# A change to a kernel

A Trainium2 kernel in raw Bass. Each change is traced through the code before it is run; then its result is given, and at the end why.

## The inputs

From the reference program:

~~~python
D_MODEL = 1024
BATCH = 1
SEQ = 256
DEPTH = 2
DEC_BATCH = 8
DEC_SEQ = 8
PAST_LEN = 2048
PAGE_SIZE = 128
D_MIX = D_MODEL
D_ATTN = D_MIX // 2
D_HG = D_MIX // 4
D_CONV = D_MIX - D_ATTN - D_HG
HEAD_DIM = 64
N_HEADS = D_ATTN // HEAD_DIM
N_KV_HEADS = 2
D_KV = N_KV_HEADS * HEAD_DIM
WINDOW = 128
ROPE_THETA = 10000.0
HG_DV = 64
HG_HEADS = D_HG // HG_DV
HG_DK = 64
D_FORGET = HG_HEADS * HG_DK
HG_CHUNK = 64
CONV_WIDTH = 3
D_IN = D_ATTN + 2 * D_KV + 2 * D_FORGET + 2 * D_HG + 3 * D_CONV
D_FF = 2816
FFN_RES_WEIGHT = 0.5
N_SUB = 3
RMS_EPS = 1e-6
NEG_BIG = -1e30
kernel_name = 'hymba_hgrn2_swa_conv_macaron_step'
F32 = jnp.float32
_drawn_inputs = setup_inputs
def setup_inputs(seed: int = 0) -> dict:
    key = jax.random.key(seed)
    ks = jax.random.split(key, 24)
    def nrm(k, shape, s):
        return jax.random.normal(k, shape, F32) * s
    win_buf = min(WINDOW, PAST_LEN)
    return {
        'x_prompt': nrm(ks[0], (BATCH, SEQ, D_MODEL), 1.0),
        'x_sample': nrm(ks[1], (DEC_BATCH, DEC_SEQ, D_MODEL), 1.0),
        'cache_k_win': nrm(ks[2], (DEPTH, DEC_BATCH, win_buf, N_KV_HEADS, HEAD_DIM), 1.0),
        'cache_v_win': nrm(ks[3], (DEPTH, DEC_BATCH, win_buf, N_KV_HEADS, HEAD_DIM), 1.0),
        'state_hgrn': nrm(ks[4], (DEPTH, DEC_BATCH, HG_HEADS, HG_DK, HG_DV), 0.5),
        'state_conv': nrm(ks[5], (DEPTH, DEC_BATCH, CONV_WIDTH - 1, D_CONV), 1.0),
        'c_prompt': nrm(ks[6], (BATCH, D_MODEL), 1.0),
        'c_sample': nrm(ks[7], (DEC_BATCH, D_MODEL), 1.0),
        'ada_w': nrm(ks[8], (DEPTH, D_MODEL, N_SUB * 3 * D_MODEL), 0.5 * D_MODEL ** -0.5),
        'ada_b': nrm(ks[9], (DEPTH, N_SUB * 3 * D_MODEL), 0.01),
        'norm_pre': 1.0 + nrm(ks[10], (DEPTH, N_SUB, D_MODEL), 0.05),
        'norm_post': 1.0 + nrm(ks[11], (DEPTH, N_SUB, D_MODEL), 0.05),
        'ffn_w_in': nrm(ks[12], (DEPTH, 2, D_MODEL, 2 * D_FF), D_MODEL ** -0.5),
        'ffn_w_out': nrm(ks[13], (DEPTH, 2, D_FF, D_MODEL), D_FF ** -0.5),
        'mix_w_in': nrm(ks[14], (DEPTH, D_MODEL, D_IN), D_MODEL ** -0.5),
        'mix_w_out': nrm(ks[15], (DEPTH, D_MIX, D_MODEL), D_MIX ** -0.5),
        'attn_sinks': nrm(ks[16], (DEPTH, N_HEADS), 0.5),
        'hgrn_lower_bounds': nrm(ks[17], (DEPTH, D_FORGET), 0.5),
        'hgrn_gnorm': 1.0 + nrm(ks[18], (DEPTH, HG_DV), 0.05),
        'conv_w': nrm(ks[19], (DEPTH, CONV_WIDTH, D_CONV), CONV_WIDTH ** -0.5),
    }
def setup_inputs(seed=0):
    import zlib
    import numpy as np
    out = dict(_drawn_inputs(seed))
    spreads = {}
    factors = {}
    for name, (base, spread) in spreads.items():
        noise = np.random.default_rng([zlib.crc32(name.encode()), seed]).standard_normal(out[name].shape)
        drawn = base * np.exp(spread * noise) if base else spread * noise
        out[name] = __import__('jax').numpy.asarray(drawn.astype(out[name].dtype))
    for name, factor in factors.items():
        out[name] = (out[name] * factor).astype(out[name].dtype)
    return out
~~~

## The kernel

This version passes the check below. Parts that the changes do not touch are left out, as marked.

~~~python
from contextlib import ExitStack
import numpy as np
import concourse.bass as bass
from concourse import mybir
F32 = mybir.dt.float32
F32R = mybir.dt.float32r
ACT = mybir.ActivationFunctionType
ALU = mybir.AluOpType
AX = mybir.AxisListType
P = 128
D = 1024
KT = D // P
DEPTH = 2
TP, NB, TS = 256, 8, 8
T = TP + NB * TS
NS = 1 + NB
DFF = 2816
FT = DFF // P
# ... lines 19 to 26 left out
IT_IN, IT_OUT, IT_MI, IT_MO = 11, 4, 5, 2
W_IN, W_OUT = KT * 256, (FT // 2) * 256
# ... lines 29 to 31 left out
OFF_MO = OFF_MI + IT_MI
OFF_F1I = OFF_MO + IT_MO
OFF_F1O = OFF_F1I + IT_IN
# ... lines 35 to 41 stand in the diff
DIAG = -1
# ... lines 43 to 57 left out
ACT_CHAIN = 7
# ... lines 59 to 65 stand in the diff
    i = np.arange(P)
# ... lines 67 to 102 left out
def trunk(nc, A, O):
    ctx = ExitStack()
    with ctx:
# ... lines 106 to 109 left out
        x = sb("x", [P, KT, T])
        y = sb("y", [P, KT, T])
        sq = sb("sq", [P, KT, T])
        hmh = sb("hmh", [P, KT, T], F32R)
        hml = sb("hml", [P, KT, T], F32R)
# ... lines 115 to 126 left out
        cT = sb("cT", [P, KT, 32])
# ... lines 128 to 145 left out
        PS = ctx.enter_context(nc.psum_tensor("PS", [P, 8, 512], F32))
# ... lines 147 to 187 left out
        s_first = [sem(f"s_first{i}") for i in range(START)]
# ... lines 189 to 191 left out
        s_used = [sem(f"s_used{i}") for i in (0, 1)]
# ... lines 193 to 232 left out
        ev = {}
        for n in ("e f g b d0 e0 z0 ends eb kh0 kh itp it ktp kt gr am ds dss obk oev osq ost orr og oh "
                  "vm dsm s0n rot qk vtp vt sc scd ex exn pt ptd pv pvd ss ssd sex sexn spt sptd spv spvd "
                  "cv cst mixl kvo exd at lbd lbe gs sc0 ob sn rp ssd2 sd ebq dec").split():
# ... lines 237 to 253 left out
        def by_seq(t, k0):
            return t[:, k0:k0 + KT, 1:NS].unsqueeze(3).to_broadcast([P, KT, NB, TS])
# ... lines 256 to 261 left out
        def _(sp):
# ... lines 263 to 267 left out
            for u in range(START):
                if u == START - 1:
                    sp.wait_ge(s_part, 2)
                sp.dma_start(first[u], ADA[(DEPTH - 1) * UNITS + U_C + 4 + u]).then_inc(s_first[u], 16)
# ... lines 272 to 279 left out
            def unit(l, u):
                conditioning(START + l * UNITS + u, ADA[l * UNITS + u])
            def ffn_in(l, f, off, uoff):
                def both(it):
                    for slot in (0, 1):
                        weights(l * ITS + off + it, slot, WIN_[(l * 2 + f) * 2 * IT_IN + it * 2 + slot], W_IN)
                both(0)
# ... lines 287 to 295 stand in the diff
                        unit(l, uoff + 1 + it)
            def ffn_out(l, f, off, uoff):
                with sp.Fori(0, IT_OUT) as it:
                    for slot in (0, 1):
                        weights(l * ITS + off + it, slot, WOUT[(l * 2 + f) * 2 * IT_OUT + it * 2 + slot], W_OUT)
                    if uoff is not None:
                        unit(l, uoff + it)
            with sp.Fori(0, DEPTH) as l:
                ffn_in(l, 0, OFF_F0I, U_A)
                ffn_out(l, 0, OFF_F0O, U_B)
                for it in range(IT_MI):
                    for slot in (0, 1):
                        weights(l * ITS + OFF_MI + it, slot, MIN_[l * 2 * IT_MI + it * 2 + slot], W_IN)
                    if it == 0:
                        unit(l, U_B + 4)
                        unit(l, U_B + 5)
                    unit(l, U_B + 6 + it)
                    if it == 0:
                        sp.wait_ge(s_used[1], l * ITS + OFF_MI + 1)
                        sp.dma_start(kc[:, :, 0:WIN], A["k"][l]).then_inc(s_cache, 16)
                        sp.dma_start(vc[:], A["v"][l]).then_inc(s_cache, 16)
                        sp.dma_start(s0[:], A["s"][l]).then_inc(s_cache, 16)
# ... lines 318 to 327 stand in the diff
                sp.wait_ge(s_x, KT * 3 * DEPTH + k + 2)
                sp.dma_start(O["x"][:, k:k + 2, :], x[:, k:k + 2, :]).then_inc(s_out, 16)
            sp.wait_ge(s_out, 16 * (KT // 2 + 7 * DEPTH))
            sp.wait_ge(s_st, 32 * DEPTH)
        @block.tensor
        def _(pe):
            mm = nc.tensor.matmul
            def mm3(out, slot, col, rhi, rlo, first, last):
                hi, lo = WHI[:, slot, col:col + P], WLO[:, slot, col:col + P]
                mm(out, hi, rhi, start=first, stop=False)
                mm(out, hi, rlo, start=False, stop=False)
                return mm(out, lo, rhi, start=False, stop=last)
            def partial(u, src=None):
                if src is None:
                    pe.wait_ge(s_ada[0], 16 * (u - START + 1))
                    pe.wait_ge(s_ada[1], 16 * (u - START + 1))
                    src = first[6]
                else:
                    pe.wait_ge(s_first[u], 16)
                pe.wait_ge(s_adp, u + 1)
                for i in (0, 1):
                    for j in range(4):
                        k = 2 * j + i
                        last = mm(PS[32 * j:32 * j + 32, 6, 0:256], cT[:, k, :], src[:, k * 256:(k + 1) * 256],
                                  start=(i == 0), stop=(i == 1))
                last.then_inc(s_part, 1)
            def summed(u):
                pe.wait_ge(s_adp, u + 2)
                pe.wait_ge(s_mod, u + 1)
                for i in (0, 1):
                    last = mm(PS[:, 7, 16 * i:16 * i + NS], adp[:, i * P:(i + 1) * P], sel, start=True, stop=True)
                last.then_inc(s_adt, 1)
            def split_ready(slot, g):
                pe.wait_ge(s_hi[slot], g + 2)
                pe.wait_ge(s_lo[slot], g + 2)
            def pair(slot, bank, norm=None, hook=None):
                if norm is not None:
                    pe.wait_ge(s_hls, norm + 1)
                for t in (0, 1):
                    for k in range(KT):
                        if norm is not None and t == 0:
                            pe.wait_ge(s_hml, KT * norm + k + 1)
                        last = mm3(PS[:, bank + t, 0:T], slot, k * 256 + t * P, hmh[:, k, :], hml[:, k, :],
                                   k == 0, k == KT - 1)
                        if hook:
                            hook(t * KT + k)
                last.then_inc(s_used[slot], 1)
            def x_stats(n):
                for k in range(SUMMED):
                    pe.wait_ge(s_sqx, KT * n + k + 1)
# ... lines 378 to 383 left out
            def ffn_in(l, f, off, uoff):
                if uoff is not None:
                    u0 = START + l * UNITS + uoff
                    partial(u0)
                def body(it, n=None):
                    g = l * ITS + off + it
# ... lines 390 to 405 stand in the diff
                    body(it)
                if uoff is not None:
                    summed(u0 + IT_IN)
            def ffn_out(l, f, off, uoff):
                pe.wait_ge(s_hl, (2 * l + f) * IT_IN + (FT // 2 + 1) // 2 + 1)
                hold(pe)
                with pe.Fori(0, IT_OUT) as it:
                    g = l * ITS + off + it
                    if uoff is not None:
                        partial(START + l * UNITS + uoff + it)
                    pe.wait_ge(s_sqp, 4 * (3 * l + 2 * f) + it + 1)
                    for slot in (0, 1):
                        split_ready(slot, g)
                        if slot:
                            pe.wait_ge(s_hl, (2 * l + f + 1) * IT_IN + 1)
                        for t in (0, 1):
                            for i in range(FT // 2):
                                k = slot * (FT // 2) + i
                                last = mm3(PS[:, 4 + t, 0:T], slot, i * 256 + t * P, hh[:, k, :], hl[:, k, :],
                                           k == 0, k == FT - 1)
                        last.then_inc(s_used[slot], 1)
                    if uoff is not None:
                        summed(START + l * UNITS + uoff + it)
            def turn(src, bank, done):
                for t in range(3):
                    for a in (0, 1):
                        w = P if t < 2 else NB * TS
# ... lines 433 to 444 stand in the diff
                last.then_inc(ev["rot"], 1)
# ... lines 446 to 450 left out
            def mixer(l):
# ... lines 452 to 459 left out
                for a in (0, 1):
                    for cp in range(3):
# ... lines 462 to 479 left out
                        if n == 2:
                            pe.wait_ge(ev["kt"], l + 1)
                            hold(pe)
                            for c2 in (0, 1):
                                for b in (0, 1):
                                    for c in (0, 1):
                                        rows = slice(64 * c, 64 * c + 64)
                                        last = mm(PS[:, 4 + c, c2 * 256 + b * P:c2 * 256 + (b + 1) * P],
                                                  ktok[rows, c2, b * P:(b + 1) * P], vtok[rows, c2, b * P:(b + 1) * P],
# ... lines 489 to 495 stand in the diff
                for t in range(NG):
                    for n in (0, 1):
# ... lines 498 to 505 stand in the diff
                hold(pe)
                for c in range(5):
                    rows = slice(64 * (c % 2), 64 * (c % 2) + 64)
                    for a in (0, 1):
# ... lines 510 to 515 left out
                        for e in (0, 1):
                            last = mm(PS[64 * e:64 * e + 64, 4 + c % 2, col:col + CH],
# ... lines 518 to 524 stand in the diff
                for a in (0, 1):
# ... lines 526 to 545 left out
                for a in (0, 1):
                    for e in (0, 1):
                        h = 2 * a + e
# ... lines 549 to 555 stand in the diff
                for b in range(NB):
# ... lines 557 to 566 left out
                for n in (0, 1):
# ... lines 568 to 574 stand in the diff
                for n in (0, 1):
# ... lines 576 to 580 left out
                for s in range(4):
                    kb, n = s // 2, s % 2
                    for t in range(NG):
# ... lines 584 to 590 stand in the diff
                    for kb in (0, 1):
# ... lines 592 to 595 left out
                for n in (0, 1):
                    for g in (0, 1):
                        c0 = (2 * n + g) * P
# ... lines 599 to 605 stand in the diff
                    rows = slice(64 * n, 64 * n + 64)
# ... lines 607 to 615 left out
            for u in range(START):
                partial(u, first[u])
                if u:
                    summed(u - 1)
            summed(START - 1)
            with pe.Fori(0, DEPTH) as l:
                ffn_in(l, 0, OFF_F0I, U_A)
                ffn_out(l, 0, OFF_F0O, U_B)
                y_stats(3 * l, 0)
                partial(START + l * UNITS + U_B + 4)
                x_stats(3 * l + 1)
                summed(START + l * UNITS + U_B + 4)
                partial(START + l * UNITS + U_B + 5)
                for it in range(IT_MI):
                    g = l * ITS + OFF_MI + it
                    split_ready(0, g)
                    pe.wait_ge(s_za, 5 * l + it + 1)
                    pair(0, 0, 3 * l + 1 if it == 0 else None)
# ... lines 634 to 646 left out
                    if it == 0:
                        summed(START + l * UNITS + U_B + 5)
                    partial(START + l * UNITS + U_B + 6 + it)
                    split_ready(1, g)
                    pe.wait_ge(s_zd, 5 * l + it + 1)
                    pair(1, 2)
# ... lines 653 to 655 left out
                    summed(START + l * UNITS + U_B + 6 + it)
# ... lines 657 to 680 stand in the diff
        @block.scalar
        def _(act):
            a_ = nc.scalar.activation
            ch = Chain(act, s_ach, ACT_CHAIN)
            def hi_split(slot, g, width):
                act.wait_ge(s_raw[slot], 16 * (g + 1))
                act.wait_ge(s_used[slot], g + 1)
                a_(WHI[:, slot, 0:width], raw[:, slot, 0:width], ACT.Copy).then_inc(s_hi[slot], 1)
            def ada_copy(u):
                act.wait_ge(s_part, u + 2)
                act.wait_ge(s_adt, u + 1)
                a_(adp[:], PS[:, 6, 0:256], ACT.Copy).then_inc(s_adp, 1)
# ... lines 693 to 702 left out
            def x_rms(n):
                act.wait_ge(s_xs, n + 1)
                for k in range(KT):
                    act.wait_ge(s_x, KT * n + k + 1)
                    a_(sq[:, k, :], x[:, k, :], ACT.Square).then_inc(s_sqx, 1)
                rms(5, rst[:], s_r, 1.0 / D, s_xst, n + 1)
            def x_norm(n, m):
                for k in range(KT):
                    act.wait_ge(s_mt, KT * n + k + 1)
                    a_(hmh[:, k, 0:TP], sq[:, k, 0:TP], ACT.Identity, bias=mod[m][:, 8 + k, 0:1]).then_inc(s_hmh, 1)
                    if k == 0:
                        act.wait_ge(s_ms, n + 1)
                        a_(seq(hmh[:]), pre[:], ACT.Copy).then_inc(s_hms, 1)
            def y_norm(n, bank):
                rms(bank, rst2[:], s_pr, 1.0 / D, s_pst, n + 1)
            def squares(out_tiles, bank, pair_):
                act.wait_ge(s_acc, pair_ + 1)
                a_(sq[:, 0:2, :], PS[:, bank:bank + 2, 0:T], ACT.Square).then_inc(s_sqd, 1)
# ... lines 721 to 730 stand in the diff
                    act.wait_ge(s_used[0], g + 2)
                    act.wait_ge(s_uread, i + 1)
                    a_(sg, PS[:, 0:2, 0:T], ACT.Silu).then_inc(s_gread, 1)
                    hi_split(0, g + 1, width)
                    if uoff is not None:
                        ada_copy(u0 + 1 + it)
                    hi_split(1, g + 1, width)
                    act.wait_ge(s_uread, i + 2)
                    a_(hh[:, bass.ds(it * 2, 2), :], hf, ACT.Copy).then_inc(s_hh, 1)
                with act.Fori(0, IT_IN - 1) as it:
                    body(it, W_IN)
                body(IT_IN - 1, W_OUT)
            def ffn_out(l, f, off, uoff, n):
                exp_set()
                def body(it, width, end=False):
                    g = l * ITS + off + it
                    if width:
                        hi_split(0, g + 1, width)
                    if uoff is not None:
                        ada_copy(START + l * UNITS + uoff + it)
                    act.wait_ge(s_used[1], g + 2)
# ... lines 752 to 754 left out
# ... lines 755 to 762 stand in the diff
                    act.wait_ge(ev["f"], l + 1)
                    a_(zf, zf, ACT.Ln).then_inc(ev["g"], 1)
                if it == 2:
                    act.wait_ge(ev["itp"], l + 1)
                    a_(vtok[:, 0:2, :], PS[:, 4, 0:512], ACT.Copy)
                    a_(vtok[0:64, 2, :], PS[0:64, 5, 0:256], ACT.Copy).then_inc(ev["it"], 1)
                    act.wait_ge(ev["d0"], 2 * l + 1)
                    a_(LV[:, 0:3, :], LV[:, 0:3, :], ACT.Exp).then_inc(ev["e0"], 1)
                    a_(eb, bb, ACT.Exp).then_inc(ev["eb"], 1)
                if it == 3:
                    act.wait_ge(ev["d0"], 2 * l + 2)
                    a_(LV[:, 3:6, :], LV[:, 3:6, :], ACT.Exp).then_inc(ev["e0"], 1)
                    act.wait_ge(ev["kh0"], l + 1)
                    a_(zf, zf, ACT.Exp).then_inc(ev["ends"], 1)
                if it == 4:
                    act.wait_ge(ev["vtp"], l + 1)
                    a_(va[:, 0:2, :], PS[:, 5, 0:256], ACT.Copy)
                    a_(va[0:64, 2, :], PS[0:64, 5, 256:384], ACT.Copy).then_inc(ev["vt"], 1)
            def mixer(l):
# ... lines 782 to 789 stand in the diff
# ... lines 790 to 793 left out
# ... lines 794 to 800 stand in the diff
# ... lines 801 to 803 left out
# ... lines 804 to 810 stand in the diff
                for n in (0, 1):
                    for g in (0, 1):
                        i = 16 + 2 * n + g
# ... lines 814 to 833 stand in the diff
# ... lines 834 to 843 left out
            for k in range(KT):
                a_(sq[:, k, :], x[:, k, :], ACT.Square).then_inc(s_sqx, 1)
            for u in range(START):
                ada_copy(u)
# ... lines 848 to 854 left out
            with act.Fori(0, DEPTH) as l:
                ch.base, ch.n = l * ACT_CHAIN, 0
                hi_split(0, l * ITS, W_IN)
                ada_copy(START + l * UNITS + U_A)
                x_norm(3 * l, 2)
                hi_split(1, l * ITS, W_IN)
                ffn_in(l, 0, OFF_F0I, U_A)
                ffn_out(l, 0, OFF_F0O, U_B, 3 * l)
                y_norm(3 * l, 0)
                ada_copy(START + l * UNITS + U_B + 4)
                hi_split(1, l * ITS + OFF_MI, W_IN)
                x_rms(3 * l + 1)
                x_norm(3 * l + 1, 0)
                ada_copy(START + l * UNITS + U_B + 5)
                for it in range(IT_MI):
                    g = l * ITS + OFF_MI + it
                    if 4 * it == Z_G:
                        silu_set()
                    act.wait_ge(s_used[0], g + 2)
                    a_(z[:, 4 * it:4 * it + 2, :], PS[:, 0:2, 0:T],
                       {Z_F: ACT.Exp, Z_G: ACT.Silu}.get(4 * it, ACT.Copy),
# ... lines 876 to 883 stand in the diff
# ... lines 884 to 890 left out
                act.dma_start(O["ks"][l], kc[:, :, TS:WIN + TS]).then_inc(s_out, 16)
# ... lines 892 to 895 left out
                for it in range(IT_MO):
                    g = l * ITS + OFF_MO + it
                    n = 12 * l + 4 + 2 * it
# ... lines 899 to 919 stand in the diff
                assert ch.n == ACT_CHAIN, ch.n
        @block.vector
        def _(dve):
# ... lines 923 to 925 left out
            def lo_split(slot, g, width):
                dve.wait_ge(s_hi[slot], g + 2)
                tt(WLO[:, slot, 0:width], raw[:, slot, 0:width], WHI[:, slot, 0:width].bitcast(F32),
                   ALU.subtract).then_inc(s_lo[slot], 1)
            def mod_out(u, m, j, bias):
                dve.wait_ge(s_adt, u + 2)
                src = PS[:, 7, 0:32].rearrange("p (i s) -> p i s", i=2)[:, :, 0:NS]
                tt(mod[m][:, bass.ds(j, 2), :], src, bias.unsqueeze(2).to_broadcast([P, 2, NS]), ALU.add)\
                    .then_inc(s_mod, 1)
            def ready(u):
                dve.wait_ge(s_mod, u + 2)
            def group_bias(m, j):
                return par[:, bass.ds(R_AB + 24 * m + j, 2)]
            def gate_ready(m, sub, weight):
                g = mod[m][:, 0:KT, :]
                post = par[:, R_POST + KT * sub:R_POST + KT * (sub + 1)]
                ch.link(stt(g, g, weight, post.unsqueeze(2).to_broadcast([P, KT, NS]), ALU.mult, ALU.mult))
            def scale_ready(m, params):
# ... lines 944 to 950 stand in the diff
                        ALU.mult, ALU.mult).then_inc(s_mt, 1)
                def low(k):
                    dve.wait_ge(s_hmh, KT * n + k + 1)
                    dve.wait_ge(s_mt, KT * n + k + 1)
                    stt(hml[:, k, 0:TP], sq[:, k, 0:TP], mod[m][:, 8 + k, 0:1], hmh[:, k, 0:TP].bitcast(F32),
                        ALU.add, ALU.subtract).then_inc(s_hml, 1)
                scaled(0)
                dve.wait_ge(s_pre, 2 * n + 1)
                done = ch.mark(tt(pre[:], pre[:], rst[:, TP:T].rearrange("p (b t) -> p b t", t=TS).unsqueeze(1)
                                  .to_broadcast([P, KT, NB, TS]), ALU.mult))
# ... lines 961 to 966 stand in the diff
                dve.wait_ge(s_ms, n + 1)
                tt(seq(hml[:]), pre[:], seq(hmh[:].bitcast(F32)), ALU.subtract).then_inc(s_hls, 1)
                for k in range(1, KT):
                    if k + 2 < KT:
                        scaled(k + 2)
                    low(k)
            def y_norm(n, m):
# ... lines 974 to 980 left out
                for k in range(KT):
                    if k + 1 < KT:
# ... lines 983 to 985 left out
            def sum_squares(n):
                for i in range(2):
                    dve.wait_ge(s_sqx, KT * n + SUMMED + 2 + i)
# ... lines 989 to 997 left out
            def ffn_in(l, f, off, uoff, m):
                if uoff is not None:
                    u0 = START + l * UNITS + uoff
                def body(it, width):
                    g = l * ITS + off + it
                    i = (2 * l + f) * IT_IN + it
                    lo_split(0, g + 1, width)
                    dve.wait_ge(s_used[1], g + 2)
                    dve.wait_ge(s_gread, i + 2)
                    dve.wait_ge(s_hl, i + 1)
                    tt(hf, sg, PS[:, 2:4, 0:T], ALU.mult).then_inc(s_uread, 1)
                    if uoff is not None:
                        mod_out(u0 + it, m, 2 * it, group_bias(m, 2 * it))
                    lo_split(1, g + 1, width)
                    dve.wait_ge(s_hh, i + 1)
                    dve.wait_ge(s_uread, i + 2)
                    tt(hl[:, bass.ds(it * 2, 2), :], hf, hh[:, bass.ds(it * 2, 2), :].bitcast(F32),
                       ALU.subtract).then_inc(s_hl, 1)
                with dve.Fori(0, IT_IN - 1) as it:
                    body(it, W_IN)
                body(IT_IN - 1, W_OUT)
                if uoff is not None:
                    mod_out(u0 + IT_IN, m, 2 * IT_IN, group_bias(m, 2 * IT_IN))
            def ffn_out(l, f, off, uoff, m, sub, n):
                ready(START + l * UNITS + (U_A if f == 0 else U_C) + 11)
# ... lines 1023 to 1027 left out
                def body(it, width, end=False):
                    g = l * ITS + off + it
                    if width:
                        lo_split(0, g + 1, width)
                    if uoff is not None and not end:
                        mod_out(START + l * UNITS + uoff + it, 1, 2 * it, group_bias(1, 2 * it))
                    add_squares(4 * n + it)
                    if not end:
                        lo_split(1, g + 1, width)
                with dve.Fori(0, IT_OUT - 1) as it:
                    body(it, W_OUT)
                body(IT_OUT - 1, W_IN if uoff is not None else 0, True)
# ... lines 1040 to 1049 stand in the diff
                if it == 0:
# ... lines 1051 to 1067 left out
                if it in (1, 2):
                    s = it - 1
                    for lv in range(3 * s, 3 * s + 3):
                        h = 1 << lv
                        b3 = bb.rearrange("p (n w) -> p n w", w=2 * h)
                        last = tt(LV[:, lv, :].rearrange("p (n w) -> p n w", w=2 * h), b3,
                                  b3[:, :, h - 1:h].to_broadcast([P, 2 * T // (2 * h), 2 * h]), ALU.subtract)
# ... lines 1075 to 1099 left out
            def mixer(l):
                dve.wait_ge(ev["rp"], 3 * l + 3)
                n = 0
                for a in (0, 1):
                    for cp in range(3):
# ... lines 1105 to 1111 left out
                        for e in (0, 1):
                            dve.wait_ge(ev["am"], 12 * l + 2 * n + e + 1)
                            v.tensor_reduce(AT[rows, 2 * a + e, cp, :],
                                            am[rows, e, 0:w * CH].rearrange("p (i t) -> p t i", t=CH),
# ... lines 1116 to 1121 stand in the diff
                              bd.unsqueeze(1).unsqueeze(1).to_broadcast([P, 2, 2, P]), ALU.mult)
# ... lines 1123 to 1131 left out
                v.tensor_copy(SC0[:, :, 128:129], sink)
# ... lines 1133 to 1147 stand in the diff
                    rows = slice(64 * e, 64 * e + 64)
# ... lines 1149 to 1168 left out
                    last = tt(s0[:, a], s0[:, a], PS[:, a, :].rearrange("p (b v) -> p b v", v=64), ALU.add)
# ... lines 1170 to 1176 stand in the diff
                               msks, ALU.mult, ALU.add)
# ... lines 1178 to 1181 left out
                zo, zr = z[:, Z_Q:Z_Q + 2, :], z[:, Z_I:Z_I + 2, :]
# ... lines 1183 to 1189 stand in the diff
                tt(s3, s3, den[:, 16:20].unsqueeze(2).to_broadcast([P, 4, 192]), ALU.mult).then_inc(ev["sexn"], 1)
                dve.wait_ge(ev["oh"], l + 1)
                dve.wait_ge(ev["og"], l + 1)
                tt(hml[:, 4:6, :], zo, hmh[:, 4:6, :].bitcast(F32), ALU.subtract).then_inc(ev["mixl"], 1)
                dve.wait_ge(ev["cst"], l + 1)
                tt(hml[:, 6:8, :], z[:, Z_CC:Z_CC + 2, :], hmh[:, 6:8, :].bitcast(F32),
                   ALU.subtract).then_inc(ev["mixl"], 1)
                for blk in (0, 1):
# ... lines 1198 to 1204 stand in the diff
            dve.wait_ge(s_load, 16 * 4)
# ... lines 1206 to 1209 left out
            tt(lbt[:, 0:DEPTH, :], lb2[:], lbt[:, 2:3, :].to_broadcast([P, DEPTH, 2]), ALU.subtract)\
# ... lines 1211 to 1218 left out
            for d in range(DEPTH):
                if d:
                    ch2.link(tt(lbt[:, 2, :], lbt[:, 2, :], lbt[:, d, :], ALU.add))
                ch2.link(tt(lb2[:, d, :], lbt[:, 2, :], lbt[:, 0, :], ALU.subtract))
            sum_squares(0)
            for u in range(START):
                mod_out(u, 2, 8 + 2 * u, par2[:, DEPTH - 1, R_AB + 56 + 2 * u:R_AB + 58 + 2 * u])
            ready(START - 1)
            scale_ready(2, par2[:, DEPTH - 1, :]).then_inc(ev["gs"], 1)
# ... lines 1228 to 1238 stand in the diff
                y_norm(3 * l, 0)
                sum_squares(3 * l + 1)
                lo_split(1, l * ITS + OFF_MI, W_IN)
                x_norm(3 * l + 1, 0)
# ... lines 1243 to 1248 stand in the diff
                    if it == 3:
# ... lines 1250 to 1252 left out
                    if it == 0:
                        mod_out(START + l * UNITS + U_B + 5, 1, 10, group_bias(1, 10))
                    mod_out(START + l * UNITS + U_B + 6 + it, 1, 12 + 2 * it, group_bias(1, 12 + 2 * it))
# ... lines 1256 to 1262 stand in the diff
                scale_ready(1, par).then_inc(ev["gs"], 1)
                dve.wait_ge(ev["gs"], 3 * l + 3)
                ch.link(v.memset(acc[:], 0.0))
                for it in range(IT_MO):
                    g = l * ITS + OFF_MO + it
# ... lines 1268 to 1287 stand in the diff
                assert ch.n == DVE_CHAIN, ch.n
        @block.gpsimd
        def _(pool):
# ... lines 1291 to 1293 left out
            for s in (*s_hi, *s_lo, *s_used, s_part, s_adp, s_adt, s_mod, s_gread, s_uread, s_hl,
# ... lines 1295 to 1299 left out
            pool.sem_inc(s_x, KT)
            rs2 = rst2[:, TP:T].rearrange("p (b t) -> p b t", t=TS).unsqueeze(1).to_broadcast([P, KT, NB, TS])
# ... lines 1302 to 1339 left out
            with pool.Fori(0, DEPTH) as l:
# ... lines 1341 to 1346 left out
                for t0, n, w in ((0, TP // CH, CH), (TP, NB, TS)):
                    b4 = bb.rearrange("p (a t) -> p a t", a=2)[:, :, t0:t0 + n * w]\
                        .rearrange("p a (n w) -> p a n w", w=w)
                    last = tt(zf[:, :, t0:t0 + n * w].rearrange("p a (n w) -> p a n w", w=w),
                              b4[:, :, :, w - 1:w].to_broadcast([P, 2, n, w]), b4, ALU.subtract)
# ... lines 1352 to 1459 left out
~~~

## The check

Each version is built for the chip and then run in the instruction-level simulator with its race detector on. The run must end, and the outputs must be finite and agree with the reference within bounds. A version can fail by a data race, a semaphore race, a deadlock, NaN or inf, wrong values, a read of memory that it has not written, or a refusal by the build. The simulator fills memory that was never written with NaN and refuses most reads of bytes that still belong to an earlier tile.

## Change 1, to the kernel above

~~~diff
--- before.py
+++ after.py
@@ -35,7 +35,6 @@
 ITS = OFF_F1O + IT_OUT
 START = 8
 UNITS = 36
-U_MIX = 23
 U_A, U_B, U_C = 0, 12, 24
 Z_F, Z_Q, Z_I, Z_K, Z_V, Z_A, Z_CC, Z_CH, Z_G, Z_B = 0, 2, 4, 6, 7, 8, 12, 14, 16, 18
 NZ = 20
@@ -59,7 +58,6 @@
 DVE_CHAIN = 45
 POOL_CHAIN = 13
 SUMMED = 5
-MIXER_UNITS = 13
 SEG = TP + 2 + NB * (TS + 2)
 def constants():
     c = np.zeros((P, NC_), np.float32)
@@ -287,9 +285,6 @@
                 if uoff is not None:
                     unit(l, uoff)
                     unit(l, uoff + 1)
-                else:
-                    for s in range(MIXER_UNITS - 4, MIXER_UNITS):
-                        unit(l, U_MIX + s)
                 with sp.Fori(1, IT_IN) as it:
                     both(it)
                     if uoff is not None:
@@ -318,10 +313,9 @@
                 for it in range(IT_MO):
                     for slot in (0, 1):
                         weights(l * ITS + OFF_MO + it, slot, MOUT[l * 2 * IT_MO + it * 2 + slot], W_IN)
-                    for s in range(MIXER_UNITS - 4):
-                        if (s > 0) == it:
-                            unit(l, U_MIX + s)
-                ffn_in(l, 1, OFF_F1I, None)
+                    if it == 0:
+                        unit(l, U_B + 11)
+                ffn_in(l, 1, OFF_F1I, U_C)
                 ffn_out(l, 1, OFF_F1O, None)
             sp.wait_ge(s_xs, 3 * DEPTH + 1)
             for k in range(0, KT, 2):
@@ -390,16 +384,12 @@
                     split_ready(0, g)
                     pe.wait_ge(s_gread, (2 * l + f) * IT_IN + it + 1)
                     pair(0, 0, n)
-                    if uoff is None and n is not None:
-                        between(l, MIXER_UNITS - 1)
                     if uoff is not None:
                         summed(u0 + it)
                         partial(u0 + 1 + it)
                     split_ready(1, g)
                     pe.wait_ge(s_uread, (2 * l + f) * IT_IN + it + 1)
                     pair(1, 2)
-                    if uoff is None and n is not None:
-                        between(l, MIXER_UNITS)
                 body(0, 3 * l + 2 * f)
                 hold(pe)
                 with pe.Fori(1, IT_IN) as it:
@@ -433,12 +423,6 @@
                         out = PS[0:w, bank + t // 2, (t % 2) * 256 + a * P:(t % 2) * 256 + (a + 1) * P]
                         last = nc.tensor.transpose(out, src(a)[:, t * P:t * P + w], ident)
                 last.then_inc(done, 1)
-            def between(l, s):
-                u = START + l * UNITS + U_MIX + s
-                if s:
-                    summed(u - 1)
-                if s < MIXER_UNITS:
-                    partial(u)
             def rotated(tiles):
                 for n, t in enumerate(tiles):
                     last = mm(PS[:, 4 + n, 0:T], rotm, z[:, t, :], start=True, stop=True)
@@ -489,7 +473,9 @@
                                                   start=True, stop=True)
                             last.then_inc(ev["ds"], 1)
                         if n == 4:
-                            between(l, 0)
+                            partial(START + l * UNITS + U_B + 11)
+                        if n == 5:
+                            summed(START + l * UNITS + U_B + 11)
                 pe.wait_ge(ev["rp"], 3 * l + 3)
                 pe.wait_ge(ev["am"], 12 * (l + 1))
                 hold(pe)
@@ -498,8 +484,8 @@
                         rows = slice(64 * n, 64 * n + 64)
                         last = mm(PS[:, 2 * n + t // 2, (t % 2) * 256:(t % 2 + 1) * 256],
                                   z[rows, Z_A + t, P:TP], z[rows, Z_K, 0:TP], start=True, stop=True)
-                last.then_inc(ev["sc"], 1)
-                between(l, 1)
+                    if t % 2:
+                        last.then_inc(ev["sc"], 1)
                 pe.wait_ge(ev["dss"], l + 1)
                 pe.wait_ge(ev["at"], 12 * (l + 1))
                 pe.wait_ge(ev["ebq"], l + 1)
@@ -518,7 +504,6 @@
                                       vtok[rows, c // 2, a * P + 64 * e:a * P + 64 * e + 64],
                                       AT[rows, 2 * a + e, c // 2, :], start=(c in (0, 4)), stop=True)
                 last.then_inc(ev["ob"], 1)
-                between(l, 2)
                 pe.wait_ge(s_cache, 48 * (l + 1))
                 pe.wait_ge(ev["scd"], 3 * l + 1)
                 hold(pe)
@@ -549,7 +534,6 @@
                         last = mm(PS[64 * e:64 * e + 64, a, :], ktok[0:64, 2, 64 * h:64 * h + 64],
                                   vm[:, h].rearrange("p b v -> p (b v)"), start=True, stop=True)
                 last.then_inc(ev["dsm"], 1)
-                between(l, 3)
                 pe.wait_ge(ev["scd"], 3 * l + 3)
                 pe.wait_ge(ev["qk"], l + 1)
                 hold(pe)
@@ -568,7 +552,6 @@
                     for t in range(NG):
                         last = nc.tensor.transpose(PS[:, 4 + n, t * P:(t + 1) * P], SC0[:, NG * n + t, 0:P], ident)
                 last.then_inc(ev["pt"], 1)
-                between(l, 4)
                 pe.wait_ge(ev["s0n"], l + 1)
                 pe.wait_ge(ev["ptd"], 3 * l + 1)
                 hold(pe)
@@ -584,7 +567,6 @@
                         last = nc.tensor.transpose(PS[:, 2 + s, t * P:(t + 1) * P],
                                                    SC1[:, NG * n + t, kb * P:(kb + 1) * P], ident)
                 last.then_inc(ev["pt"], 1)
-                between(l, 5)
                 pe.wait_ge(ev["ptd"], 3 * l + 2)
                 hold(pe)
                 for n in (0, 1):
@@ -599,7 +581,6 @@
                         nc.tensor.transpose(PS[:, 4, c0:c0 + P], SS[:, n, g, 0:WIN], ident)
                         last = nc.tensor.transpose(PS[0:64, 5, c0:c0 + P], SS[:, n, g, WIN:192], ident)
                 last.then_inc(ev["pt"], 1)
-                between(l, 6)
                 pe.wait_ge(ev["ptd"], 3 * l + 3)
                 hold(pe)
                 for n in (0, 1):
@@ -657,24 +638,27 @@
                 mixer(l)
                 for it in range(IT_MO):
                     g = l * ITS + OFF_MO + it
+                    split_ready(0, g)
                     if it == 0:
-                        pe.wait_ge(ev["mixl"], 3 * (l + 1))
+                        pe.wait_ge(ev["mixl"], 3 * l + 2)
+                        for ks in (range(4, KT), range(4)):
+                            if ks[0] == 0:
+                                pe.wait_ge(ev["mixl"], 3 * (l + 1))
+                            for t in (0, 1):
+                                for k in ks:
+                                    last = mm3(PS[:, t, 0:T], 0, k * 256 + t * P, hmh[:, k, :], hml[:, k, :],
+                                               k == 4, k == 3)
+                        last.then_inc(s_used[0], 1)
                     else:
                         pe.wait_ge(s_sqp, 12 * l + 6)
-                    split_ready(0, g)
-                    pair(0, 0)
-                    between(l, MIXER_UNITS - 6 + 2 * it)
+                        pair(0, 0)
                     split_ready(1, g)
                     if it == 1:
                         pe.wait_ge(s_sqp, 12 * l + 7)
                     pair(1, 2)
-                    if it < IT_MO - 1:
-                        between(l, MIXER_UNITS - 5 + 2 * it)
                 y_stats(3 * l + 1, 4)
-                between(l, MIXER_UNITS - 3)
                 x_stats(3 * l + 2)
-                between(l, MIXER_UNITS - 2)
-                ffn_in(l, 1, OFF_F1I, None)
+                ffn_in(l, 1, OFF_F1I, U_C)
                 ffn_out(l, 1, OFF_F1O, None)
                 y_stats(3 * l + 2, 0)
                 x_stats(3 * l + 3)
@@ -721,10 +705,7 @@
                 return a_(y[:, out_tiles, :], PS[:, bank:bank + 2, 0:T], ACT.Copy)
             def ffn_in(l, f, off, uoff):
                 silu_set()
-                if uoff is None:
-                    copy_u(l, MIXER_UNITS - 1)
-                else:
-                    u0 = START + l * UNITS + uoff
+                u0 = START + l * UNITS + uoff
                 def body(it, width):
                     g = l * ITS + off + it
                     i = (2 * l + f) * IT_IN + it
@@ -755,8 +736,6 @@
                 with act.Fori(0, IT_OUT - 1) as it:
                     body(it, W_OUT)
                 body(IT_OUT - 1, W_IN if uoff is not None else 0, True)
-            def copy_u(l, s):
-                ada_copy(START + l * UNITS + U_MIX + s)
             def forget(l, it):
                 zf = z[:, Z_F:Z_F + 2, :]
                 if it == 1:
@@ -782,8 +761,7 @@
                 act.wait_ge(ev["ktp"], l + 1)
                 a_(ktok[:, 0:2, :], PS[:, 4, 0:512], ACT.Copy)
                 a_(ktok[0:64, 2, :], PS[0:64, 5, 0:256], ACT.Copy).then_inc(ev["kt"], 1)
-                for s in range(2):
-                    copy_u(l, s)
+                ada_copy(START + l * UNITS + U_B + 11)
                 act.wait_ge(ev["cv"], l + 1)
                 a_(hmh[:, 6:8, :], z[:, Z_CC:Z_CC + 2, :], ACT.Copy).then_inc(ev["cst"], 1)
                 act.wait_ge(ev["ob"], l + 1)
@@ -794,7 +772,6 @@
                 act.wait_ge(ev["ex"], 2 * l + 1)
                 for h in range(NH):
                     a_(SC1[:, h, :], SC1[:, h, :], ACT.Exp, bias=mx[:, 8 + h:9 + h], accum_out=den[:, 8 + h:9 + h])
-                copy_u(l, 2)
                 act.wait_ge(ev["oev"], 2 * (l + 1))
                 a_(z[:, Z_I:Z_I + 2, :], z[:, Z_Q:Z_Q + 2, :], ACT.Square).then_inc(ev["osq"], 1)
                 act.wait_ge(ev["ex"], 2 * l + 2)
@@ -804,7 +781,6 @@
                 act.wait_ge(ev["ost"], l + 1)
                 ch.link(a_(z[:, Z_I:Z_I + 2, :], PS[:, 4:6, 0:T], ACT.Ln, bias=EPS, scale=1.0 / HD))
                 a_(z[:, Z_I:Z_I + 2, :], z[:, Z_I:Z_I + 2, :], ACT.Exp, scale=-0.5).then_inc(ev["orr"], 1)
-                copy_u(l, 3)
                 act.wait_ge(ev["pt"], 3 * l + 1)
                 a_(PT[:, 0:2, :], PS[:, 4:6, :], ACT.Copy).then_inc(ev["ptd"], 1)
                 act.wait_ge(ev["sex"], l + 1)
@@ -814,20 +790,17 @@
                         last = a_(SS[:, n, g, :], SS[:, n, g, :], ACT.Exp, bias=mx[:, i:i + 1],
                                   accum_out=den[:, i:i + 1])
                 last.then_inc(ev["exd"], 1)
-                copy_u(l, 4)
                 act.wait_ge(ev["og"], l + 1)
                 a_(hmh[:, 4:6, :], z[:, Z_Q:Z_Q + 2, :], ACT.Copy).then_inc(ev["oh"], 1)
                 act.wait_ge(ev["pv"], 3 * l + 1)
                 a_(hmh[:, 0:4, 0:P], PS[:, 0, :].rearrange("p (a t) -> p a t", a=4), ACT.Copy).then_inc(ev["pvd"], 1)
                 act.wait_ge(ev["pt"], 3 * l + 2)
                 a_(PT[:, :, :], PS[:, 2:6, :], ACT.Copy).then_inc(ev["ptd"], 1)
-                copy_u(l, 5)
                 act.wait_ge(ev["pt"], 3 * l + 3)
                 a_(PC, PS[:, 4, :], ACT.Copy)
                 a_(PN, PS[0:64, 5, :], ACT.Copy).then_inc(ev["ptd"], 1)
                 act.wait_ge(ev["pv"], 3 * l + 2)
                 a_(hmh[:, 0:4, P:TP], PS[:, 1, :].rearrange("p (a t) -> p a t", a=4), ACT.Copy).then_inc(ev["pvd"], 1)
-                copy_u(l, 6)
                 act.wait_ge(ev["pv"], 3 * l + 3)
                 for a in range(4):
                     last = a_(hmh[:, a, TP:T].rearrange("p (b t) -> p b t", t=TS),
@@ -876,8 +849,11 @@
                        scale=-1.0 if 4 * it == Z_F else 1.0).then_inc(s_za, 1)
                     hi_split(0, g + 1, W_IN)
                     ada_copy(START + l * UNITS + U_B + 6 + it)
+                    if it == 4:
+                        forget(l, it)
                     hi_split(1, g + 1, W_IN)
-                    forget(l, it)
+                    if it < 4:
+                        forget(l, it)
                 exp_set()
                 mixer(l)
                 act.wait_ge(ev["dss"], l + 1)
@@ -899,21 +875,18 @@
                     act.wait_ge(s_used[0], g + 2)
                     squares(slice(4 * it, 4 * it + 2), 0, n).then_inc(s_sqp, 1)
                     hi_split(0, g + 1, W_IN)
-                    copy_u(l, MIXER_UNITS - 6 + 2 * it)
                     act.wait_ge(s_used[1], g + 2)
                     squares(slice(4 * it + 2, 4 * it + 4), 2, n + 1).then_inc(s_sqp, 1)
                     if it < IT_MO - 1:
                         hi_split(1, g + 1, W_IN)
-                        copy_u(l, MIXER_UNITS - 5 + 2 * it)
                 y_norm(3 * l + 1, 4)
-                copy_u(l, MIXER_UNITS - 3)
                 hi_split(1, l * ITS + OFF_F1I, W_IN)
                 x_rms(3 * l + 2)
                 x_norm(3 * l + 2, 1)
-                copy_u(l, MIXER_UNITS - 2)
                 act.wait_ge(s_out, 16 * 7 * (l + 1))
                 act.wait_ge(s_st, 32 * (l + 1))
-                ffn_in(l, 1, OFF_F1I, None)
+                ada_copy(START + l * UNITS + U_C)
+                ffn_in(l, 1, OFF_F1I, U_C)
                 ffn_out(l, 1, OFF_F1O, None, 3 * l + 2)
                 y_norm(3 * l + 2, 0)
                 x_rms(3 * l + 3)
@@ -944,7 +917,7 @@
                 sc = mod[m][:, 16:24, :]
                 pre = params[:, R_PRE + KT * m:R_PRE + KT * (m + 1)]
                 return stt(sc, sc, 1.0, pre.unsqueeze(2).to_broadcast([P, KT, NS]), ALU.add, ALU.mult)
-            def x_norm(n, m):
+            def x_norm(n, m, also=None):
                 dve.wait_ge(s_r, n + 1)
                 def scaled(k):
                     stt(sq[:, k, 0:TP], x[:, k, 0:TP], mod[m][:, 16 + k, 0:1], rst[:, 0:TP],
@@ -961,6 +934,8 @@
                 scaled(1)
                 ch.wait(done)
                 tt(pre[:], pre[:], by_seq(mod[m], 8), ALU.add).then_inc(s_ms, 1)
+                if also:
+                    also()
                 low(0)
                 scaled(2)
                 dve.wait_ge(s_hms, n + 1)
@@ -1040,10 +1015,6 @@
                 if uoff is not None:
                     it = IT_OUT - 1
                     mod_out(START + l * UNITS + uoff + it, 1, 2 * it, group_bias(1, 2 * it))
-            def between(l, s):
-                if s:
-                    m, j = (1, 22) if s == 1 else (2, 2 * (s - 2))
-                    mod_out(START + l * UNITS + U_MIX + s - 1, m, j, group_bias(m, j))
             def forget(l, it):
                 zf = z[:, Z_F:Z_F + 2, :]
                 zq1 = z[:, Z_Q:Z_Q + 2, :].rearrange("p a t -> p (a t)")
@@ -1116,6 +1087,7 @@
                                             AX.X, ALU.add).then_inc(ev["at"], 1)
                         n += 1
                 dve.wait_ge(ev["at"], 12 * (l + 1))
+                mod_out(START + l * UNITS + U_B + 11, 1, 22, group_bias(1, 22))
                 dve.wait_ge(ev["ds"], l + 1)
                 for c in (0, 1):
                     last = tt(DS[:, :, c], PS[:, 4 + c, :].rearrange("p (c a v) -> p c a v", c=2, a=2),
@@ -1133,15 +1105,13 @@
                 v.tensor_copy(SC1[:, :, 256:257], sink)
                 v.tensor_copy(SS[:, :, :, 192:193],
                               par[:, R_SINKS:R_SINKS + 2].unsqueeze(2).unsqueeze(3).to_broadcast([P, 2, 2, 1]))
-                dve.wait_ge(ev["sc"], l + 1)
-                for i in range(4):
+                for i in (0, 2, 1, 3):
+                    dve.wait_ge(ev["sc"], 2 * l + i % 2 + 1)
                     last = stt(SC1[:, 2 * i:2 * i + 2, 0:256], PS[:, i, :].rearrange("p (h k) -> p h k", h=2), SCALE,
                                mskp.unsqueeze(1).to_broadcast([P, 2, 256]), ALU.mult, ALU.add)
                 last.then_inc(ev["scd"], 1)
                 dve.wait_ge(ev["scd"], 3 * l + 1)
                 v.tensor_reduce(mx[:, 8:16], SC1, AX.X, ALU.max, negate=True).then_inc(ev["ex"], 1)
-                between(l, 1)
-                between(l, 2)
                 dve.wait_ge(ev["obk"], l + 1)
                 dve.wait_ge(ev["oev"], 2 * l + 1)
                 for e in (0, 1):
@@ -1170,7 +1140,6 @@
                 last.then_inc(ev["s0n"], 1)
                 tt(SC1[:, :, 0:256], SC1[:, :, 0:256], den[:, 8:16].unsqueeze(2).to_broadcast([P, 8, 256]),
                    ALU.mult).then_inc(ev["ssd"], 1)
-                between(l, 3)
                 dve.wait_ge(ev["ss"], l + 1)
                 for n in (0, 1):
                     last = stt(SS[:, n, :, 0:192], PS[:, 2 + n, 0:384].rearrange("p (g k) -> p g k", g=2), SCALE,
@@ -1183,7 +1152,6 @@
                 dve.wait_ge(ev["orr"], l + 1)
                 ch.link(stt(zo, zo, par[:, R_GN:R_GN + 1], zr, ALU.mult, ALU.mult))
                 tt(zo, zo, z[:, Z_G:Z_G + 2, :], ALU.mult).then_inc(ev["og"], 1)
-                between(l, 4)
                 dve.wait_ge(ev["exd"], 2 * l + 2)
                 ch.link(v.reciprocal(den[:, 16:20], den[:, 16:20]))
                 s3 = SS.rearrange("p n g k -> p (n g) k")[:, :, 0:192]
@@ -1198,7 +1166,6 @@
                     dve.wait_ge(ev["pvd"], 3 * l + blk + 1)
                     tt(hml[:, 0:4, blk * P:(blk + 1) * P], PS[:, blk, :].rearrange("p (a t) -> p a t", a=4),
                        hmh[:, 0:4, blk * P:(blk + 1) * P].bitcast(F32), ALU.subtract)
-                    between(l, 5 + blk)
                 dve.wait_ge(ev["pvd"], 3 * l + 3)
                 tt(seq(hml[:, 0:4, :]), PS[:, 2, 0:256].rearrange("p (b a t) -> p a b t", a=4, t=TS),
                    seq(hmh[:, 0:4, :].bitcast(F32)), ALU.subtract).then_inc(ev["mixl"], 1)
@@ -1228,11 +1195,10 @@
             dve.wait_ge(ev["gs"], 1)
             with dve.Fori(0, DEPTH) as l:
                 ch.base, ch.n = l * DVE_CHAIN, 0
-                lo_split(0, l * ITS, W_IN)
                 v.tensor_copy(lbc[:, 0, :], lb2[:, l, :])
                 ts(lbc[:, 1, :], lb2[:, l, :], -1.0, 1.0, ALU.mult, ALU.add)
                 ch.link(v.tensor_copy(par[:], par2[:, l, :]))
-                x_norm(3 * l, 2)
+                x_norm(3 * l, 2, lambda: lo_split(0, l * ITS, W_IN))
                 lo_split(1, l * ITS, W_IN)
                 ffn_in(l, 0, OFF_F0I, U_A, 0)
                 ffn_out(l, 0, OFF_F0O, U_B, 0, 0, 3 * l)
@@ -1243,6 +1209,8 @@
                 mod_out(START + l * UNITS + U_B + 4, 1, 8, group_bias(1, 8))
                 for it in range(IT_MI):
                     g = l * ITS + OFF_MI + it
+                    if it == 4:
+                        forget(l, it)
                     lo_split(0, g + 1, W_IN)
                     dve.wait_ge(s_used[1], g + 2)
                     v.tensor_copy(z[:, 4 * it + 2:4 * it + 4, :], PS[:, 2:4, 0:T]).then_inc(s_zd, 1)
@@ -1256,7 +1224,8 @@
                     lo_split(1, g + 1, W_IN)
                     if it == 3:
                         sines(l, 1)
-                    forget(l, it)
+                    if it < 4:
+                        forget(l, it)
                 mixer(l)
                 ready(START + l * UNITS + U_B + 11)
                 gate_ready(1, 1, 1.0)
@@ -1268,20 +1237,14 @@
                     n = 12 * l + 4 + 2 * it
                     add_squares(n)
                     lo_split(0, g + 1, W_IN)
-                    between(l, MIXER_UNITS - 6 + 2 * it)
                     add_squares(n + 1)
                     if it < IT_MO - 1:
-                        between(l, MIXER_UNITS - 5 + 2 * it)
                         lo_split(1, g + 1, W_IN)
                 y_norm(3 * l + 1, 1)
                 sum_squares(3 * l + 2)
                 lo_split(1, l * ITS + OFF_F1I, W_IN)
-                between(l, MIXER_UNITS - 3)
                 x_norm(3 * l + 2, 1)
-                between(l, MIXER_UNITS - 2)
-                between(l, MIXER_UNITS - 1)
-                ffn_in(l, 1, OFF_F1I, None, 2)
-                between(l, MIXER_UNITS)
+                ffn_in(l, 1, OFF_F1I, U_C, 2)
                 ffn_out(l, 1, OFF_F1O, None, 2, 2, 3 * l + 2)
                 y_norm(3 * l + 2, 2)
                 sum_squares(3 * l + 3)
~~~

### Trace

1. The hunks in order.
- Constants: `U_MIX` and `MIXER_UNITS` go.
- SP `ffn_in`: the `else` branch of four mixer units goes.
- SP output projection: one `unit(l, U_B + 11)` at `it == 0`, then `ffn_in` with `U_C`.
- PE `ffn_in`: the `between` calls go. The helper `between` goes too.
- PE mixer: `partial(U_B+11)` at `n == 4` and `summed` at `n == 5` (banks 6, 7). `ev["sc"]` gets two increments per layer. Seven `between` calls go.
- PE output projection: `it == 0` runs k = 4..7 after `mixl >= 3l+2`, then k = 0..3 after `3l+3`, into banks 0 and 1.
- ACT: one `ada_copy(U_B+11)` in the mixer, `ada_copy(U_C)` before the second `ffn_in`, `forget(4)` ahead of `hi_split(1)`, and the `copy_u` calls go.
- DVE: an `also` hook in `x_norm`, one `mod_out(U_B+11)`, the `sc` order 0, 2, 1, 3, `forget(4)` moved to the head of its trip, and the `between` calls go.

2. Unit numbering: is every unit still produced once? `U_A` gives 0..11. `U_B` gives 12..15 in `ffn_out`, then 16, 17, 18..22 and 23 (`U_B + 11`). `U_C` gives 24..35: `partial(u0)`, `partial(u0 + 1 + it)` for it = 0..10, and `summed(u0 + IT_IN)`. The total is 36 = `UNITS`. The old `U_MIX` range 23..35 held the same units, so threshold counts on `s_part`, `s_adp`, `s_adt` and `s_mod` stay continuous from layer to layer.

3. Does unit 23 hang?
- SP issues it after both slots of `OFF_MO + 0`. Those raw slots are released by the splits of `OFF_MI + 4`, which run in trip 3 of the input projection.
- PE `partial(23)` waits `s_adp >= u+1`, from `ada_copy(22)` in trip 4.
- ACT `ada_copy(23)` follows the `ktok` copies and waits `s_part >= u+2` and `s_adt >= u+1`. PE supplies both, the latter through `summed(22)`.
- `summed(23)` at `n == 5` waits that copy, and `s_mod >= u+1` from `mod_out(22)` in DVE's trip 4.
- DVE's `mod_out(23)` waits `s_adt >= u+2`, which PE reaches at `n == 5`.
No printed edge points back. `ready(U_B + 11)` then covers mod[1] columns 22 and 23 before their use.

4. Does the `U_C` pipeline close?
- SP: `both(0)`, unit 24, unit 25, then trips 1..10 bring units 26..35.
- PE: `partial(24)`, then trip 0 does `summed(24)` and `partial(25)`; trip 10 does `summed(34)` and `partial(35)`; `summed(35)` comes last.
- ACT: `ada_copy(24)`, then `ada_copy(u0+1+it)` up to 35.
- DVE: `mod_out(u0+it, 2, 2*it, ...)` and a last one at column 22, with bias columns 48..71 of the group table.
mod[2] was last read by `x_norm(3l, 2)`, long finished, and `ready(... U_C + 11)` in `ffn_out` guards the later use. The forms match those for `U_A`, with the same operand shapes.

5. `ev["sc"]`: PE increments at t = 1 and t = 3, that is 2l+1 and 2l+2. After t = 1, banks 0 (n=0) and 2 (n=1) are full; after t = 3, banks 1 and 3. DVE takes i = 0, 2 at `2l + 1` and i = 1, 3 at `2l + 2`. The Trainium skill's tensor-engine page states that matmuls complete in program order, so one increment on the n = 1 matmul also covers the n = 0 matmul. The two engines work in different banks. Correct, as far as waiters on `sc` are printed.

6. `also` in `x_norm`: `lo_split(0, l*ITS)` now runs after `s_ms`. It waits `s_hi[0]`, which ACT raises at the head of the layer before `ada_copy(U_A)`. PE needs `s_lo[0]` only in `body(0)`. Nothing earlier in DVE's `x_norm` depends on that body. No cycle.

7. `forget(4)` moved: on ACT it waits `ev["vtp"]`, then reads bank 5. The PE lines raising `vtp` are left out. If they follow `pair(1, 2)`, ACT would merely wait before `hi_split(1)`, which needs that pair anyway. DVE's trip-4 body is left out and cannot be judged.

8. The split output projection. Question: are banks 0 and 1 free when PE passes `mixl >= 3l+2`? DVE raises `mixl` three times:
- after `tt(hml[:, 4:6, :], zo, ...)`: 3l+1;
- after `tt(hml[:, 6:8, :], ...)`: 3l+2;
- after the final subtract from `PS[:, 2, 0:256]`: 3l+3.
Between the second and third stands
`for blk in (0, 1):` with `dve.wait_ge(ev["pvd"], 3 * l + blk + 1)` and a `tt` reading `PS[:, blk, :]`.
So DVE reads bank 0 and bank 1 after the increment PE now waits on.

9. What PE does there, l = 0: it passes `mixl >= 2`, then k = 4, t = 0 issues `mm3(PS[:, 0, 0:T], ..., k == 4, ...)` with `start=True`, overwriting bank 0 columns 0..319 on all partitions. After k = 7, t = 1 does the same to bank 1. Only then comes `wait_ge(mixl, 3)`. The accumulation itself is sound (start at 4, stop at 3 in each bank), and hmh/hml 4..7 are covered by `mixl` 2. The destination is the trouble: bank 0 may still hold the block-0 attention result for DVE, bank 1 the block-1 result.

10. Could another wait order them? PE's `split_ready(0, g)` concerns splits from trip 4. The last printed PE wait in the mixer is `ptd >= 3l+3`. On ACT that follows the first `pvd` copy of bank 0, so ACT's bank-0 read is ordered. ACT's bank-1 copy `a_(hmh[:, 0:4, P:TP], PS[:, 1, :]...)` is issued after the `ptd` increment, so that wait does not cover it. DVE's block reads happen after `pvd` and increment nothing until the last subtract. The old code waited `mixl >= 3(l+1)` before the first matmul, which closed all of this; that wait now sits behind eight k-by-t products. PE lines 607 to 615 are left out and are not guessed at.

11. Consequence: a TensorE write to banks 0 and 1 is unordered with DVE reads of banks 0 and 1 and with the ACT read of bank 1. The Trainium skill's PSUM page says two engines on one bank and quadrant collide even on disjoint bytes. Here the columns overlap as well, so an unlucky schedule also spoils hml and hmh 0..3.

12. Remaining places: `s_used[0]` still gets one increment in trip 0, through `last.then_inc(s_used[0], 1)`. ACT's `ada_copy(U_C)` follows the `s_out` waits, and PE's `partial(24)` depends on neither. The removed `between` waits on `s_adp` and `s_mod` may have ordered other banks; the bank uses printed keep their own waits.

13. Weighing: the conditioning move and the `sc` split look consistent. The early start of the output projection rests on a count that precedes two reads of its destination banks, on every layer, and no printed line orders them. The forecast is that the race detector reports a conflict on bank 0 or 1. The only escape would be an unseen wait in PE's last mixer lines, which the old code did not need.

Verdict before the run: it fails with a data race (chance of passing: 7 in 100).

### Result

The version failed with a data race.

~~~text
PsumBankConflict: PSUM bank conflict (core 0): PE WRITE(PS) and the earlier DVE READ(PS) both use PSUM bank 0, partitions 0-31, and nothing orders them: the earlier instruction is DVE instruction #280 and engine PE is only synchronized with DVE instructions through #279.
Prior Instruction I-4840 : DVE TensorTensor wait:S[e_pvd]>=R[DVE_tmp_4164] out=[dt.float32r@hml_set:[[2560, 128], [320, 4], [1, 128]]] in=[dt.float32@PS_set:[[4096, 128], [1, 512]], dt.float32@hmh_set:[[2560, 128], [320, 4], [1, 128]]] op=AluOpType.subtract 
Current Instruction I-2470 :  PE Matmult wait:S[e_mixl]>=R[PE_tmp_1363] out=[dt.float32@PS_set:[[4096, 128], [1, 320]]] in=[dt.float32r@hmh_set+1280:[[2560, 128], [1, 320]], dt.float32r@WHI_set+1024:[[5632, 128], [1, 128]]] start_tensor_calc=True stop_tensor_calc=False tile_size=(128, 128) tile_position=(0, 0) 
~~~

## Trying a fix

Steps 8 to 11 found it. PE I-2470, the k = 4 start after `mixl >= 3l+2`, writes bank 0; I-4840, DVE #280, is the bank-0 subtract, while that count covers only #279. The second increment must follow both block reads; bank 1's `pvd` wait also orders ACT.

~~~diff
--- before.py
+++ after.py
@@ -1162,9 +1162,10 @@
                 dve.wait_ge(ev["cst"], l + 1)
                 tt(hml[:, 6:8, :], z[:, Z_CC:Z_CC + 2, :], hmh[:, 6:8, :].bitcast(F32),
-                   ALU.subtract).then_inc(ev["mixl"], 1)
+                   ALU.subtract)
                 for blk in (0, 1):
                     dve.wait_ge(ev["pvd"], 3 * l + blk + 1)
-                    tt(hml[:, 0:4, blk * P:(blk + 1) * P], PS[:, blk, :].rearrange("p (a t) -> p a t", a=4),
-                       hmh[:, 0:4, blk * P:(blk + 1) * P].bitcast(F32), ALU.subtract)
+                    last = tt(hml[:, 0:4, blk * P:(blk + 1) * P], PS[:, blk, :].rearrange("p (a t) -> p a t", a=4),
+                              hmh[:, 0:4, blk * P:(blk + 1) * P].bitcast(F32), ALU.subtract)
+                last.then_inc(ev["mixl"], 1)
                 dve.wait_ge(ev["pvd"], 3 * l + 3)
                 tt(seq(hml[:, 0:4, :]), PS[:, 2, 0:256].rearrange("p (b a t) -> p a b t", a=4, t=TS),
~~~

The second `mixl` increment now follows the subtracts from banks 0 and 1, and still follows the hml 4 to 7 writes. The total stays three per layer, and k = 4..7 can still run before the last subtract. No printed wait that DVE needs on the way comes from the delayed PE matmuls, so no cycle appears. Left-out waits around the moved `forget` and the dropped `between` calls may hide another fault; that is the main risk. Chance of passing: 80 in 100.

The patched version passed the check.

The run confirms that the patched version passes the simulator check; it was not run on a chip. The patch cures the fault. "The second increment must follow both block reads" is too strict: that increment could stay if PE waited for another one placed after them. Given up is the overlap of the k = 4..7 matmuls with the block-1 copy and the two block subtracts; the block-0 copy was already ordered before them by PE's `ptd` wait. Their overlap with the last subtract remains possible.

## Why change 1 failed

The deciding rule is on the Trainium skill's PSUM page: accesses by two engines to one bank and quadrant need an order between them. An overlap raises `PSUM_COLLISION`, and colliding reads mostly get wrong data, so a run on a chip could return wrong values. Before the change, PE's first matmul of the output projection waited for `3 * (l + 1)` on `mixl`, a count that the last subtract completes, after both block reads.

The trace in hindsight. Steps 8 to 11 decided it, and they hold: the wait, the reads that follow its count and the banks are the right ones.

The result settles the doubt about an unseen wait in PE's left-out last mixer lines: none ordered this pair. Step 7 rested on left-out lines for `vtp` and DVE's trip body; the patched version keeps that move and passes in the simulator. Step 12's doubt over the removed `between` waits led to no report there either.

To carry over. When a matmul group is started earlier by lowering the semaphore count it waits for, check every access by another engine to its destination PSUM banks that the old count covered and the new one does not, and not only the operands it reads.
